# A change to a kernel

A Trainium2 kernel in Tile. Each change is traced through the code before it is run; then its result is given, and at the end why.

## The inputs

From the reference program:

~~~python
D_MODEL = 1024
BATCH = 1
SEQ = 1024
DEPTH = 1
D_MIX = D_MODEL
D_POOL = D_MIX // 2
POOL_WINDOWS = (2, 4, 8, 16)
N_POOL_GROUPS = len(POOL_WINDOWS)
POOL_GROUP = D_POOL // N_POOL_GROUPS
HEAD_DIM = 64
D_ATTN = D_MIX - D_POOL
N_HEADS = D_ATTN // HEAD_DIM
N_KV_HEADS = 2
GQA_GROUP = N_HEADS // N_KV_HEADS
D_KV = N_KV_HEADS * HEAD_DIM
WINDOW = 128
BLOCK = 128
IN_WIDTHS = (D_POOL, D_POOL, D_ATTN, D_KV, D_KV, D_ATTN)
D_IN = sum(IN_WIDTHS)
EPS = 1e-6
NEG_INF = -1e30
kernel_name = "hybrid_pool_swa_sink_parallel_heads"
_drawn_inputs = setup_inputs
def setup_inputs(seed: int = 0) -> dict:
    key = jax.random.key(seed)
    ks = jax.random.split(key, 9)
    x = jax.random.normal(ks[0], (BATCH, SEQ, D_MODEL), jnp.float32)
    w_in = jax.random.normal(ks[1], (DEPTH, D_MODEL, D_IN), jnp.float32) * D_MODEL ** -0.5
    pool_w = jax.random.normal(ks[2], (DEPTH, N_POOL_GROUPS, POOL_GROUP, POOL_GROUP), jnp.float32) * POOL_GROUP ** -0.5
    pool_scale = 1.0 + 0.1 * jax.random.normal(ks[3], (DEPTH, D_POOL), jnp.float32)
    attn_sinks = 0.5 * jax.random.normal(ks[4], (DEPTH, N_HEADS), jnp.float32)
    w_out = jax.random.normal(ks[5], (DEPTH, D_MIX, D_MODEL), jnp.float32) * D_MIX ** -0.5
    norm_pre = 1.0 + 0.1 * jax.random.normal(ks[6], (DEPTH, D_MODEL), jnp.float32)
    norm_post = 1.0 + 0.1 * jax.random.normal(ks[7], (DEPTH, D_MODEL), jnp.float32)
    return {"x": x, "w_in": w_in, "pool_w": pool_w, "pool_scale": pool_scale,
            "attn_sinks": attn_sinks, "w_out": w_out, "norm_pre": norm_pre, "norm_post": norm_post}
def setup_inputs(seed=0):
    import zlib
    import numpy as np
    out = dict(_drawn_inputs(seed))
    spreads = {}
    factors = {'attn_sinks': 5.971}
    for name, (base, spread) in spreads.items():
        noise = np.random.default_rng([zlib.crc32(name.encode()), seed]).standard_normal(out[name].shape)
        drawn = base * np.exp(spread * noise) if base else spread * noise
        out[name] = __import__('jax').numpy.asarray(drawn.astype(out[name].dtype))
    for name, factor in factors.items():
        out[name] = (out[name] * factor).astype(out[name].dtype)
    return out
~~~

## The kernel

This version passes the check below.

~~~python
from contextlib import ExitStack
from itertools import chain
import concourse.bass as bass
import concourse.tile as tile
from concourse import mybir
from concourse._compat import with_exitstack
from concourse.masks import make_identity
F16 = mybir.dt.float16
F32 = mybir.dt.float32
BF16 = mybir.dt.bfloat16
I32 = mybir.dt.int32
U16 = mybir.dt.uint16
AF = mybir.ActivationFunctionType
ALU = mybir.AluOpType
ENG = mybir.EngineType
AX = mybir.AxisListType
PSUM = bass.MemoryType.PSUM
P = 128
S = 1024
D = 1024
KT = D // P
NB = S // P
HD = 64
EPS = 1e-6
NEG = -1e30
WINDOWS = (2, 4, 8, 16)
PAD = 8
EXP_MASK = 0x7F800000
@with_exitstack
def trunk(ctx: ExitStack, tc, x, w_in, pool_w, pool_scale, attn_sinks, w_out, norm_pre, norm_post, out):
    nc = tc.nc
    x = x[0]
    out = out[0]
    w_in = w_in[0].rearrange("(kt p) n -> p kt n", p=P)
    w_out = w_out[0]
    const = ctx.enter_context(tc.tile_pool(name="const", bufs=1))
    big = ctx.enter_context(tc.tile_pool(name="big", bufs=1))
    wst = ctx.enter_context(tc.tile_pool(name="wst", bufs=3))
    t4 = ctx.enter_context(tc.tile_pool(name="t4", bufs=6))
    small = ctx.enter_context(tc.tile_pool(name="small", bufs=4))
    att = tc.alloc_tile_pool(name="att", bufs=1)
    ps_acc = ctx.enter_context(tc.tile_pool(name="ps_acc", bufs=3, space=PSUM))
    ps_sc = ctx.enter_context(tc.tile_pool(name="ps_sc", bufs=2, space=PSUM))
    ps_tr = ctx.enter_context(tc.tile_pool(name="ps_tr", bufs=2, space=PSUM))
    ps_pv = ctx.enter_context(tc.tile_pool(name="ps_pv", bufs=1, space=PSUM))
    def col(name, bufs=None):
        return small.tile([P, 1], F32, tag=name, name=name, bufs=bufs)
    def work(name, n=S):
        t = t4.tile([P, PAD + S], F32, tag="t4", name=name)
        return t[:, :n]
    def half_of(half):
        return slice(half * 512, (half + 1) * 512)
    def block_of(n):
        return slice(n * P, (n + 1) * P)
    def pow2_of(absmax, p, s, e=14):
        nc.vector.tensor_scalar(
            p.bitcast(I32), absmax.bitcast(I32), EXP_MASK, None, op0=ALU.bitwise_and
        )
        nc.vector.tensor_scalar(p, p, 2.0**-40, 2.0**-e, op0=ALU.max, op1=ALU.mult)
        nc.vector.reciprocal(s, p)
    def all_max(m):
        a = col("amall")
        nc.gpsimd.partition_all_reduce(a, m, P, bass.bass_isa.ReduceOp.max)
        return a
    def absmax(src, m=None):
        axis = AX.X if len(src.shape) == 2 else AX.XY
        m = col("am") if m is None else m
        nc.vector.tensor_reduce(m, src, axis=axis, op=ALU.max, apply_absolute_value=True)
        return m
    def abssum(src, junk):
        m = col("as")
        nc.scalar.activation(junk.bitcast(BF16), src, AF.Abs, accum_out=m)
        return m
    def split(src, s, hi, lo):
        nc.scalar.activation(hi, src, AF.Copy, scale=s)
        nc.vector.scalar_tensor_tensor(lo, src, s, hi, op0=ALU.mult, op1=ALU.subtract)
    x_tiles = {}
    def load_x(tt):
        t = work(f"x{tt}")
        nc.sync.dma_start(t, x[block_of(tt), :])
        x_tiles[tt] = t
    def cols_of(kind, c):
        if kind == "u":
            return [(c * P, P)]
        if kind == "pg":
            return [(512 + c * P, P)]
        if kind == "q":
            return [(1024 + c * HD, HD), (1024 + 256 + c * HD, HD)]
        if kind == "k":
            return [(1536, P)]
        if kind == "v":
            return [(1664, P)]
        return [(1792 + c * HD, HD), (1792 + 256 + c * HD, HD)]
    raws = {}
    def load_w(ch, t=None):
        if t is None:
            t = wst.tile([P, KT, P], F32, tag="wraw", name="wraw", bufs=2)
        else:
            t = t.rearrange("p (kt n) -> p kt n", n=P)
        o = 0
        for c0, n in cols_of(*ch):
            nc.sync.dma_start(t[:, :, o : o + n], w_in[:, :, c0 : c0 + n])
            o += n
        raws[ch] = t
    order = (
        [("v", 0), ("k", 0)]
        + [("q", c) for c in range(4)]
        + [("u", c) for c in range(4)]
        + [("pg", c) for c in range(4)]
        + [("ag", c) for c in range(4)]
    )
    load_x(0)
    load_w(order[0])
    gk = const.tile([P, KT], F32, name="gk")
    nc.scalar.dma_start(gk, norm_pre[0].rearrange("(kt p) -> p kt", p=P))
    load_x(1)
    load_x(2)
    load_w(order[1])
    load_x(3)
    gkmax = const.tile([P, 1], F32, name="gkmax")
    nc.vector.tensor_reduce(gkmax, gk, axis=AX.X, op=ALU.max, apply_absolute_value=True)
    ident = const.tile([P, P], F32, name="ident")
    make_identity(nc, ident)
    warm = const.tile([P, 512], F16, name="warm")
    nc.vector.memset(warm, 0.0)
    def warm_up(n):
        t = ps_pv.tile([P, 512], F32, tag="pv", name="warmed")
        for _ in range(n):
            nc.tensor.matmul(t, warm[:, :P], warm, start=True, stop=True)
    mhalf = const.tile([P, 1], F32, name="mhalf")
    nc.gpsimd.memset(mhalf, -0.5)
    hT = big.tile([P, 2, KT, S], F16, tag="hT", name="hT")
    cat = big.tile([P, KT, S], F32, name="cat")
    kst = att.tile([P, 2, 2, S], F16, name="kst")
    qst = att.tile([P, 8, S], F16, name="qst")
    wo = big.tile([P, 2, KT, D], F16, name="wo")
    vst = att.tile([P, 2, NB, P], F16, name="vst")
    whl = {}
    wp = {}
    def bound_w(ch, w=None):
        raw = raws[ch]
        if w is None:
            w = wst.tile([P, 2, KT, P], F16, tag="whl", name="whl")
        whl[ch] = w
        m = absmax(raw) if ch[0] in ('k',) else abssum(raw, w[:, 0])
        b = col("wb")
        nc.vector.tensor_tensor(b, m, gkmax, op=ALU.mult)
        return b
    def gain_w(ch, dst, eng, k0, k1):
        r = raws[ch][:, k0:k1, :]
        g = gk[:, k0:k1].unsqueeze(2).broadcast_to(list(r.shape))
        eng.tensor_tensor(dst[:, k0:k1, :], r, g, op=ALU.mult)
    def scale_w(ch, a, e=14):
        p = col("wp", bufs=8)
        s = col("ws")
        pow2_of(a, p, s, e)
        wp[ch] = p
        return s
    def split_w(ch, s):
        split(raws.pop(ch), s, whl[ch][:, 0], whl[ch][:, 1])
    def prep_w(ch):
        b = bound_w(ch)
        gain_w(ch, raws[ch], nc.gpsimd, 0, KT)
        split_w(ch, scale_w(ch, all_max(b)))
    def unscale(ch):
        u = col("wu", bufs=4)
        nc.vector.tensor_scalar(u, wp[ch], 2.0**-9, None, op0=ALU.mult)
        return u
    rstds = {}
    h_tiles = {}
    def norm_scan(tt):
        junk = t4.tile([P, 1024], BF16, tag="gt", name="junk", bufs=2)
        ss = col("ss")
        nc.scalar.activation(junk, x_tiles[tt], AF.Square, accum_out=ss)
        ms = col("ms")
        nc.vector.tensor_scalar(
            ms, ss, 2.0**-18 / D, 2.0**-18 * EPS, op0=ALU.mult, op1=ALU.add
        )
        rstd = col("rstd")
        nc.gpsimd.tensor_tensor(rstd, ms, mhalf, op=ALU.pow)
        rstds[tt] = rstd
    def norm_scale(tt):
        h = work(f"h{tt}")
        xt, rstd = x_tiles.pop(tt), rstds.pop(tt)
        a, b = half_of(0), half_of(1)
        nc.vector.tensor_scalar(h[:, a], xt[:, a], rstd, None, op0=ALU.mult)
        nc.gpsimd.tensor_tensor(h[:, b], xt[:, b], rstd.broadcast_to([P, 512]), op=ALU.mult)
        h_tiles[tt] = h
    def norm_dma(tt):
        xt, rstd = x_tiles.pop(tt), rstds.pop(tt)
        t = t4.tile([P, 2 * (PAD + S)], F16, tag="t4", name=f"hl{tt}")
        hl = t[:, : 2 * S].rearrange("p (a d) -> p a d", a=2)
        split(xt, rstd, hl[:, 0], hl[:, 1])
        nc.sync.dma_start_transpose(
            hT[:, :, :, block_of(tt)].rearrange("p a k t -> p (a k) t"), t[:, : 2 * S]
        )
    def norm_flip(tt, b):
        pool, tag = ((ps_tr, "tr"), (ps_sc, "sc"))[b]
        tp = pool.tile([P, 512], F32, tag=tag, name="tp")
        for i in range(4):
            nc.tensor.transpose(tp[:, block_of(i)], h_tiles[tt][:, block_of(4 * b + i)], ident)
        tv = tp.rearrange("p (i t) -> p i t", t=P)
        ks = slice(4 * b, 4 * b + 4)
        hi = hT[:, 0, ks, block_of(tt)]
        nc.scalar.copy(hi, tv)
        nc.vector.tensor_tensor(hT[:, 1, ks, block_of(tt)], tv, hi, op=ALU.subtract)
    PASSES = ((0, 0), (0, 1), (1, 0))
    DOWN = 2.0**-19
    def v_tile(tt):
        w = whl[("v", 0)]
        pv = ps_acc.tile([P, 512], F32, tag="acc", name="pv")
        n = 0
        for a, b in PASSES:
            for k in range(KT):
                nc.tensor.matmul(
                    pv[:, :P], hT[:, b, k, block_of(tt)], w[:, a, k, :],
                    start=n == 0, stop=n == 3 * KT - 1,
                )
                n += 1
        split(pv[:, :P], DOWN, vst[:, 0, tt, :], vst[:, 1, tt, :])
    def proj(ch, half):
        w = whl[ch]
        acc = ps_acc.tile([P, 512], F32, tag="acc", name="acc")
        n = 0
        for k in range(KT):
            for a, b in PASSES:
                nc.tensor.matmul(
                    acc, w[:, a, k, :], hT[:, b, k, half_of(half)],
                    start=n == 0, stop=n == 3 * KT - 1,
                )
                n += 1
        return acc
    halves = (slice(0, HD), slice(HD, P))
    def finish_k(acc, half):
        hs = half_of(half)
        for kv in range(2):
            own, other = halves[kv], halves[1 - kv]
            split(acc[own], DOWN, kst[own, 0, kv, hs], kst[own, 1, kv, hs])
            for part in range(2):
                nc.vector.tensor_copy(kst[other, part, kv, hs], kst[own, part, kv, hs])
    def finish_q(c, acc, half):
        hs = half_of(half)
        for kv in range(2):
            own, other = halves[kv], halves[1 - kv]
            split(acc[own], DOWN, qst[own, 2 * c + kv, hs], qst[other, 2 * c + kv, hs])
    vo = const.tile([P, 1], F32, name="vo")
    ku = const.tile([P, 1], F32, name="ku")
    qu = const.tile([P, 4], F32, name="qu")
    def scale_v():
        nc.vector.tensor_scalar(vo, wp[("v", 0)], 2.0**-2, None, op0=ALU.mult)
    def scale_k():
        nc.vector.tensor_scalar(ku, wp[("k", 0)], 2.0**20 * HD**-0.5, None, op0=ALU.mult)
    def scale_q(c):
        nc.vector.tensor_scalar(qu[:, c : c + 1], wp[("q", c)], ku, None, op0=ALU.mult)
    KH = KT // 2
    tsum = wo.rearrange("p a k d -> p (a k d)").rearrange(
        "p (i a k t) -> p i a k t", i=4, a=2, k=KH
    )
    def part_of_cat(r0, i=2):
        t = cat[:, r0 : r0 + 2, :].rearrange("p r t -> p (r t)").bitcast(F16)
        return t.rearrange("p (i a k t) -> p i a k t", i=i, a=2, t=P)
    def right_sums(t, ha1, ha2, hb1, hb2, engines=(nc.vector,) * 4):
        t1, t2, t3, t4_ = t
        e1, e2, e3, e4 = engines
        e1.tensor_tensor(t1, ha2, ha1, op=ALU.subtract)
        e3.tensor_tensor(t3, hb2, ha2, op=ALU.subtract)
        e2.tensor_tensor(t2, hb2, t1, op=ALU.subtract)
        e4.tensor_tensor(t4_, hb1, t2, op=ALU.subtract)
    def token_sums(n):
        right_sums(
            [tsum[:, i, :, :, block_of(n)] for i in range(4)],
            *(
                hT[:, :, kh * KH : (kh + 1) * KH, th * 512 + n * P : th * 512 + (n + 1) * P]
                for kh in range(2) for th in range(2)
            ),
        )
    def left_sums(w, s):
        s1, s2, s3, s4 = (s[:, i] for i in range(4))
        w1a, w1b, w2a, w2b = (c[:, :, kh * KH : (kh + 1) * KH] for c in w for kh in range(2))
        nc.vector.tensor_tensor(s1, w2a, w2b, op=ALU.add)
        nc.vector.tensor_tensor(s2, s1, w1a, op=ALU.subtract)
        nc.vector.tensor_tensor(s3, w1a, w2a, op=ALU.subtract)
        nc.vector.tensor_tensor(s4, w1b, s2, op=ALU.subtract)
    def operands(w, s, right, t):
        def wk(c, kh):
            return lambda a, k: w[c][:, a, kh * KH + k, :]
        def sk(i):
            return lambda a, k: s[:, i, a, k, :]
        def hk(kh, th):
            return lambda a, k: right[:, a, kh * KH + k, half_of(th)]
        def tk(i):
            return lambda a, k: t[:, i, a, k, :]
        def high(c, th):
            return [(w[c][:, 0, k, :], right[:, 0, k, half_of(th)]) for k in range(KT)]
        def cross(left, right):
            return [(left(a, k), right(1 - a, k)) for a in range(2) for k in range(KH)]
        return wk, sk, hk, tk, high, cross
    def products(acc, pairs):
        for i, (a, b) in enumerate(pairs):
            nc.tensor.matmul(acc, a, b, start=i == 0, stop=i == len(pairs) - 1)
    def scale_pair(chs, bounds):
        b = col("wb")
        nc.vector.tensor_tensor(b, *bounds, op=ALU.max)
        s = scale_w(chs[0], all_max(b), 12)
        wp[chs[1]] = wp[chs[0]]
        return s
    def prep_pair(chs, w):
        bounds = [bound_w(ch, t) for ch, t in zip(chs, w)]
        for ch in chs:
            gain_w(ch, raws[ch], nc.gpsimd, 0, KT)
        s = scale_pair(chs, bounds)
        for ch in chs:
            split_w(ch, s)
    def pair(w, s, y, scale, pushes=()):
        wk, sk, hk, tk, high, cross = operands(w, s, hT, tsum)
        n = [0]
        def mm(pairs):
            if n[0] in pushes:
                push_attention()
            pool, tag = ((ps_acc, "acc"), (ps_tr, "tr"))[n[0] % 2]
            n[0] += 1
            acc = pool.tile([P, 512], F32, tag=tag, name="pacc")
            products(acc, pairs)
            return acc
        def copy(dst, acc):
            nc.scalar.activation(dst, acc, AF.Copy, scale=scale)
        def add(dst, acc, src):
            nc.vector.scalar_tensor_tensor(dst, acc, scale, src, op0=ALU.mult, op1=ALU.add)
        y11, y12, y21, y22 = (c[:, half_of(th)] for c in y for th in range(2))
        copy(y12, mm(cross(wk(0, 0), hk(0, 0))))
        add(y11, mm(high(0, 0) + cross(wk(0, 1), hk(1, 0))), y12)
        copy(y22, mm(high(1, 1)))
        copy(y21, mm(high(1, 0) + cross(wk(1, 1), tk(3))))
        add(y12, mm(cross(sk(1), tk(1))), y12)
        v_ = t4.tile([P, 512], F32, tag="gt", name="v", bufs=2)
        add(v_, mm(cross(sk(2), tk(2))), y12)
        nc.gpsimd.tensor_tensor(y21, y21, v_, op=ALU.add)
        nc.gpsimd.tensor_tensor(y22, y22, v_, op=ALU.add)
        p5 = t4.tile([P, 512], F32, tag="gt", name="p5", bufs=2)
        copy(p5, mm(cross(sk(0), tk(0))))
        nc.gpsimd.tensor_tensor(y12, y12, p5, op=ALU.add)
        nc.gpsimd.tensor_tensor(y22, y22, p5, op=ALU.add)
        add(y12, mm(high(0, 1) + cross(sk(3), hk(1, 1))), y12)
    sinks = const.tile([P, 8], F32, name="sinks")
    nsinks = const.tile([P, 8], F32, name="nsinks")
    pscale = const.tile([P, 4], F32, name="pscale")
    pw = const.tile([P, 4, P], F32, name="pw")
    post = const.tile([P, D], F32, name="post")
    early = const.tile([P, 1], F32, name="early")
    scales = const.tile([P, NB // 2], F32, name="scales")
    eps_of = const.tile([P, NB // 2, 2], F32, name="eps_of")
    bias = const.tile([P, 8, P], BF16, name="bias")
    bias0 = const.tile([P, 8, P], BF16, name="bias0")
    own_key = const.tile([P, 2, P], BF16, name="own_key")
    invc = const.tile([P, 16], F32, name="invc")
    sinks_r = const.tile([P, 8], F32, name="sinks_r")
    def load_constants():
        nc.sync.dma_start(sinks_r, attn_sinks[0:1, :].partition_broadcast(P))
        nc.sync.dma_start(pscale, pool_scale[0].rearrange("(g p) -> p g", p=P))
        nc.sync.dma_start(pw, pool_w[0].rearrange("g c d -> c g d"))
        nc.sync.dma_start(post, norm_post[0:1, :].partition_broadcast(P))
    def constants():
        nc.gpsimd.tensor_copy(
            sinks.rearrange("p (c kv) -> p c kv", kv=2),
            sinks_r.rearrange("p (kv c) -> p c kv", kv=2),
        )
        nc.gpsimd.tensor_scalar(nsinks, sinks, -1.0, 0.0, op0=ALU.mult, op1=ALU.add)
        cnt = const.tile([P, 16], F32, name="cnt")
        nc.gpsimd.iota(
            cnt, [[1, 16]], base=1, channel_multiplier=0, allow_small_or_imprecise_dtypes=True
        )
        nc.vector.reciprocal(invc, cnt)
        nc.gpsimd.memset(own_key, 1.0)
        nc.gpsimd.affine_select(
            own_key, own_key, pattern=[[0, 2], [-1, P]], compare_op=ALU.is_ge, fill=0.0,
            base=0, channel_multiplier=1,
        )
        near = work("near", P)
        far = work("far", P)
        for t, base in ((near, 0), (far, P)):
            nc.gpsimd.iota(
                t, [[-1, P]], base=base, channel_multiplier=1,
                allow_small_or_imprecise_dtypes=True,
            )
        nc.vector.copy_predicated(far, own_key[:, 0, :].bitcast(U16), near)
        for j in range(8):
            h = j // 2 + 4 * (j % 2)
            nc.gpsimd.tensor_scalar(
                bias[:, j, :], far, -(2.0 ** -(h + 1)), 0.0, op0=ALU.mult, op1=ALU.add
            )
        nc.gpsimd.affine_select(
            bias0, bias, pattern=[[0, 8], [-1, P]], compare_op=ALU.is_ge, fill=NEG,
            base=0, channel_multiplier=1,
        )
    att_s = {}
    def scores(n):
        st = att.tile([P, 8, P], F32, tag="st", name="st", bufs=2)
        for c in range(4):
            sc = ps_sc.tile([P, 2, 2, P], F32, tag="sc", name="sc")
            k0 = 0 if n else 1
            for kv in range(2):
                for part in range(2):
                    nc.tensor.matmul(
                        sc[:, kv, k0:, :], qst[:, 2 * c + kv, block_of(n)],
                        kst[:, part, kv, (n - 1 + k0) * P : (n + 1) * P],
                        start=part == 0, stop=part == 1,
                    )
            if n:
                nc.vector.copy_predicated(
                    sc[:, :, 0, :], own_key.bitcast(U16), sc[:, :, 1, :]
                )
            nc.vector.scalar_tensor_tensor(
                st[:, 2 * c : 2 * c + 2, :], sc[:, :, k0, :], qu[:, c : c + 1],
                (bias if n else bias0)[:, 2 * c : 2 * c + 2, :], op0=ALU.mult, op1=ALU.add,
            )
        negm = small.tile([P, 8], F32, tag="negm", name="negm")
        nc.vector.tensor_reduce(negm, st, axis=AX.X, op=ALU.max, negate=True)
        nc.vector.tensor_tensor(negm, negm, nsinks, op=ALU.min)
        sums = small.tile([P, 8], F32, tag="sums", name="sums")
        for j in range(8):
            nc.scalar.activation(
                st[:, j, :], st[:, j, :], AF.Exp, bias=negm[:, j : j + 1],
                accum_out=sums[:, j : j + 1],
            )
        es = small.tile([P, 8], F32, tag="es", name="es")
        nc.vector.tensor_tensor(es, sinks, negm, op=ALU.add)
        nc.scalar.activation(es, es, AF.Exp)
        nc.vector.tensor_tensor(sums, sums, es, op=ALU.add)
        r = small.tile([P, 8], F32, tag="r", name="r")
        nc.vector.reciprocal(r, sums)
        nc.gpsimd.tensor_tensor(st, st, r.unsqueeze(2).broadcast_to([P, 8, P]), op=ALU.mult)
        att_s[n] = st
    att_p = {}
    def transposes(n):
        st = att_s.pop(n)
        ph = att.tile([P, 2, 8, P], F16, tag="ph", name="ph")
        split(st, 4096.0, ph[:, 0], ph[:, 1])
        full = att.tile([P, 2, 8, P], F16, tag="full", name="full")
        nc.sync.dma_start_transpose(
            full.rearrange("p a j t -> p (a j) t"), ph.rearrange("p a j s -> p (a j s)")
        )
        if n == 0:
            att_p[n] = [(0, full)]
            return
        own = att.tile([P, 2, 8, P], F16, tag="own", name="own")
        f, o = (t.rearrange("p a j t -> p (a j) t") for t in (full, own))
        nc.gpsimd.affine_select(
            o, f, pattern=[[0, 16], [1, P]], compare_op=ALU.is_ge, fill=0.0,
            base=0, channel_multiplier=-1,
        )
        nc.gpsimd.affine_select(
            f, f, pattern=[[0, 16], [-1, P]], compare_op=ALU.is_ge, fill=0.0,
            base=-1, channel_multiplier=1,
        )
        att_p[n] = [(n, own), (n - 1, full)]
    def pv_mm(n):
        parts = att_p.pop(n)
        pv = ps_pv.tile([P, 512], F32, tag="pv", name="pvo")
        total = 3 * len(parts)
        i = 0
        for tt, t in parts:
            for a, b in PASSES:
                for kv in range(2):
                    nc.tensor.matmul(
                        pv[kv * HD : (kv + 1) * HD, :],
                        vst[:, a, tt, kv * HD : (kv + 1) * HD], t[:, b, kv::2, :],
                        start=i == 0, stop=i == total - 1,
                    )
                i += 1
        nc.scalar.activation(
            cat[:, 4:8, block_of(n)], pv.rearrange("p (c t) -> p c t", t=P), AF.Copy, scale=vo
        )
    def pool_windows(g, ug):
        w = WINDOWS[g]
        cur = ug
        d = 1
        while d < w:
            nxt = work("win", PAD + S)
            if 2 * d < w:
                nc.gpsimd.memset(nxt[:, :PAD], 0.0)
            eng = nc.vector if g >= 2 else nc.gpsimd
            eng.tensor_tensor(
                nxt[:, PAD:], cur[:, PAD:], cur[:, PAD - d : PAD - d + S], op=ALU.add
            )
            cur = nxt
            d *= 2
        res = work("pooled")
        nc.vector.scalar_tensor_tensor(
            res, cur[:, PAD:], 1.0 / w, ug[:, PAD:], op0=ALU.mult, op1=ALU.subtract
        )
        first = slice(PAD, PAD + w - 1)
        nc.gpsimd.tensor_tensor(cur[:, first], cur[:, first], invc[:, : w - 1], op=ALU.mult)
        nc.gpsimd.tensor_tensor(res[:, : w - 1], cur[:, first], ug[:, first], op=ALU.subtract)
        return res
    def pool_mm(g, res):
        for half in range(2):
            acc = ps_acc.tile([P, 512], F32, tag="acc", name="pacc")
            nc.tensor.matmul(acc, pw[:, g, :], res[:, half_of(half)], start=True, stop=True)
            nc.scalar.activation(
                cat[:, g, half_of(half)], acc, AF.Copy, scale=pscale[:, g : g + 1]
            )
    krow = const.tile([P, KT], F32, name="krow")
    def prep_wo(k):
        raw = work(f"wo{k}")
        if k < 4:
            nc.sync.dma_start(raw, w_out[block_of(k), :])
        else:
            for kv in range(2):
                r0 = 512 + (k - 4 + 4 * kv) * HD
                nc.sync.dma_start(raw[kv * HD : (kv + 1) * HD, :], w_out[r0 : r0 + HD, :])
        s = col("wos")
        m = absmax(raw) if k < 4 else abssum(raw, wo[:, 0, k, :])
        pow2_of(m, krow[:, k : k + 1], s, 12)
        split(raw, s, wo[:, 0, k, :], wo[:, 1, k, :])
    late = {}
    def close_attention():
        att.release()
        lp = ctx.enter_context(tc.tile_pool(name="late", bufs=1, reuse_waits="tile"))
        late["t"] = lp.tile([P, 4, 2, KH, 512], F16, name="wt")
        late["pool"] = lp
    def wo_sums(k):
        right_sums(
            [late["t"][:, i, :, k, :] for i in range(4)],
            *(wo[:, :, kh * KH + k, half_of(th)] for kh in range(2) for th in range(2)),
            engines=(nc.vector, nc.vector, nc.vector, nc.gpsimd),
        )
    out_in = {}
    def pair_of(j):
        return cat[:, :, 2 * j * P : 2 * (j + 1) * P]
    def early_max():
        absmax(pair_of(0)[:, : KT - 1], early)
    def scale_out(j):
        cs = pair_of(j)
        if j == 0:
            m = absmax(cs[:, KT - 1, :])
            nc.vector.tensor_tensor(m, m, early, op=ALU.max)
        else:
            m = absmax(cs)
        s, eps = scales[:, j : j + 1], eps_of[:, j, :]
        pow2_of(all_max(m), col("cp"), s, 12)
        for b in range(2):
            nc.vector.tensor_scalar(eps[:, b : b + 1], s, s, EPS, op0=ALU.mult, op1=ALU.mult)
    def two_prep(j):
        xr = [work(f"xr{2 * j + b}") for b in range(2)]
        for b in range(2):
            nc.sync.dma_start(xr[b], x[block_of(2 * j + b), :])
        cs = pair_of(j)
        if j % 2 == 0:
            c = late["pool"].tile([P, 2, KT, 2 * P], F16, tag="c", name="c")
            sm = late["pool"].tile([P, 4, 2, KH, P], F16, tag="s", name="sm")
        else:
            both = big.tile([P, 2, 2 * KT * P * 2], F16, tag="hT", name="both")
            c = both[:, 0].rearrange("p (a k t) -> p a k t", a=2, k=KT)
            sm = both[:, 1].rearrange("p (i a k t) -> p i a k t", i=4, a=2, k=KH)
        w = [c[:, :, :, block_of(b)] for b in range(2)]
        s, eps = scales[:, j : j + 1], [eps_of[:, j, b : b + 1] for b in range(2)]
        for b in range(2):
            nc.scalar.activation(w[b][:, 0], cs[:, :, block_of(b)], AF.Copy, scale=s)
        out_in[j] = (xr, eps, w, sm)
        yield
        if 2 <= j + 1 < NB // 2:
            scale_out(j + 1)
            yield
        nc.vector.scalar_tensor_tensor(
            c[:, 1], cs, s, c[:, 0], op0=ALU.mult, op1=ALU.subtract
        )
        yield
        left_sums(w, sm)
        yield
    def two_mm(j, nxt):
        xr, eps, w, sm = out_in.pop(j)
        wk, sk, hk, tk, high, cross = operands(w, sm, wo, late["t"])
        def step():
            next(nxt, None)
        def mm(pool, tag, pairs):
            acc = pool.tile([P, 512], F32, tag=tag, name="y")
            products(acc, pairs)
            return acc
        last = j == NB // 2 - 1
        o = [work(f"o{2 * j + b}") for b in range(2)]
        if last:
            yp = late["pool"].tile([P, 2, D], F32, tag="c", name="yp")
        halves_of = [[o[blk][:, half_of(nh)] for nh in range(2)] for blk in range(2)]
        (y11, y12), (y21, y22) = halves_of
        squares, factors = ([], []), {}
        def square(src, blk):
            junk = wst.tile([P, 512], BF16, tag="whl", name="junk")
            q = col("yss")
            nc.scalar.activation(junk, src, AF.Square, accum_out=q)
            squares[blk].append(q)
        def factor(blk):
            for q in squares[blk]:
                nc.vector.scalar_tensor_tensor(
                    eps[blk], q, 1.0 / D, eps[blk], op0=ALU.mult, op1=ALU.add
                )
            factors[blk] = col("yf")
            nc.gpsimd.tensor_tensor(factors[blk], eps[blk], mhalf, op=ALU.pow)
        def finish(blk):
            f = factors[blk]
            for nh in range(2):
                hs = half_of(nh)
                y = halves_of[blk][nh]
                rows = xr[blk][:, hs]
                if last:
                    nc.vector.scalar_tensor_tensor(
                        y, yp[:, blk, hs], f, rows, op0=ALU.mult, op1=ALU.add
                    )
                else:
                    nc.vector.scalar_tensor_tensor(
                        y, y, f, post[:, hs], op0=ALU.mult, op1=ALU.mult
                    )
                    nc.gpsimd.tensor_tensor(y, y, rows, op=ALU.add)
                q = nc.scalar if last and nh == 1 else nc.sync
                q.dma_start(out[block_of(2 * j + blk), hs], y)
        def close(blk, nh, acc):
            y = halves_of[blk][nh]
            add(y, acc, y)
            square(y, blk)
            if last:
                hs = half_of(nh)
                nc.vector.tensor_tensor(yp[:, blk, hs], y, post[:, hs], op=ALU.mult)
        def add(dst, acc, src):
            nc.vector.tensor_tensor(dst, acc, src, op=ALU.add)
        def make_y11():
            return mm(ps_acc, "acc", high(0, 0) + cross(wk(0, 1), hk(1, 0)))
        step()
        a22 = mm(ps_pv, "pv", high(1, 1))
        a11 = None if last else make_y11()
        nc.scalar.copy(y11, mm(ps_acc, "acc", cross(wk(0, 0), hk(0, 0))))
        a6 = mm(ps_acc, "acc", cross(sk(1), tk(1)))
        add(y12, a6, y11)
        step()
        if not last:
            close(0, 0, a11)
        add(y21, mm(ps_tr, "tr", cross(sk(2), tk(2))), y12)
        step()
        nc.scalar.copy(y22, mm(ps_sc, "sc", cross(sk(0), tk(0))))
        eng = nc.vector if last else nc.gpsimd
        eng.tensor_tensor(y12, y12, y22, op=ALU.add)
        eng.tensor_tensor(y22, y22, y21, op=ALU.add)
        step()
        a12 = mm(ps_sc, "sc", high(0, 1) + cross(sk(3), hk(1, 1)))
        close(1, 1, a22)
        close(0, 1, a12)
        if not last:
            factor(0)
            finish(0)
        step()
        a21 = mm(ps_tr, "tr", high(1, 0) + cross(wk(1, 1), tk(3)))
        close(1, 0, a21)
        if last:
            a11 = make_y11()
        factor(1)
        finish(1)
        if last:
            close(0, 0, a11)
            factor(0)
            finish(0)
    v, k = order[:2]
    parts = [part_of_cat(r) for r in (0, 4, 0)]
    sums = [part_of_cat(r, 4) for r in (2, 6, 2, 2)]
    with tc.manual_schedule(engines={ENG.PE, ENG.Activation, ENG.DVE, ENG.Pool, ENG.SP}):
        norm_scan(0)
        norm_scale(0)
        bv = bound_w(v)
        gained = work("gained").rearrange("p (kt n) -> p kt n", n=P)
        gain_w(v, gained, nc.vector, 0, 4)
        av = all_max(bv)
        gain_w(v, gained, nc.gpsimd, 4, KT)
        raws[v] = gained
        sv = scale_w(v, av)
        norm_flip(0, 0)
        norm_flip(0, 1)
        warm_up(10)
        split_w(v, sv)
        norm_scan(1)
        norm_scale(1)
        norm_scan(2)
        flips, ahead = 6, 5
        for tt in range(1, NB):
            if tt + 3 < NB:
                load_x(tt + 3)
            if tt + 2 < NB:
                norm_scan(tt + 2)
            if tt + 1 < NB:
                (norm_scale if tt + 1 < flips else norm_dma)(tt + 1)
            if tt < flips:
                norm_flip(tt, 0)
                norm_flip(tt, 1)
            if tt == 1:
                bk = bound_w(k)
                gain_w(k, raws[k], nc.gpsimd, 0, 4)
            if tt == 2:
                gain_w(k, raws[k], nc.gpsimd, 4, KT)
                ak = all_max(bk)
            if tt == 3:
                sk = scale_w(k, ak)
            if tt == 4:
                split_w(k, sk)
                for j, ch in enumerate(order[2:4]):
                    load_w(ch, cat[:, 4 + j, :])
            if tt == 6:
                bq = [bound_w(ch, parts[0][:, j]) for j, ch in enumerate(order[2:4])]
                for ch in order[2:4]:
                    gain_w(ch, raws[ch], nc.gpsimd, 0, KT)
            if tt <= ahead:
                v_tile(tt - 1)
            if tt == 7:
                ka = proj(k, 0)
                for t in range(ahead, NB):
                    v_tile(t)
                sq = scale_pair(order[2:4], bq)
                for ch in order[2:4]:
                    split_w(ch, sq)
                load_constants()
                scale_k()
                finish_k(ka, 0)
    constants()
    scale_v()
    ATT = [0, 1, 3, 4, 6, 7, 9, 10, 12, 13]
    nblk = [0]
    def push_attention():
        n = nblk[0]
        if n < NB:
            scores(n)
        if 1 <= n <= NB:
            transposes(n - 1)
        if 2 <= n <= NB + 1:
            pv_mm(n - 2)
        nblk[0] += 1
    for n in range(4):
        token_sums(n)
    finish_k(proj(k, 1), 1)
    pooled = []
    for p in range(4):
        chs = order[2 + 2 * p : 4 + 2 * p]
        nxt = order[4 + 2 * p : 6 + 2 * p]
        if p < 3:
            w = parts[p]
            w = [w[:, 0], w[:, 1]]
        else:
            w = [whl[ch] for ch in chs]
        left_sums(w, sums[p])
        for ch in nxt:
            load_w(ch)
        if p < 2:
            prep_pair(nxt, [parts[p + 1][:, j] for j in range(2)])
        elif p == 2:
            prep_pair(nxt, [None, None])
        else:
            prep_w(nxt[0])
        if p < 2:
            for _, c in chs:
                scale_q(c)
            y = [work("yq") for _ in chs]
            pair(w, sums[p], y, 1.0)
            for (_, c), t in zip(chs, y):
                for half in range(2):
                    finish_q(c, t[:, half_of(half)], half)
        else:
            wu = unscale(chs[0])
            ug = [work("ug", PAD + S) for _ in chs]
            for t in ug:
                nc.gpsimd.memset(t[:, :PAD], 0.0)
            pair(w, sums[p], [t[:, PAD:] for t in ug], wu, ((), (), (0, 2, 7), (0, 4, 7))[p])
            for (_, c), t in zip(chs, ug):
                pooled.append((c, pool_windows(c, t)))
            if p == 3:
                for _ in range(2):
                    pool_mm(*pooled.pop(0))
    first = 10
    for i, ch in enumerate(order[first:], start=first):
        kind, c = ch
        if i + 2 < len(order):
            load_w(order[i + 2])
        if i + 1 < len(order):
            prep_w(order[i + 1])
        wu = unscale(ch)
        k = c + (4 if kind == "ag" else 0)
        prep_wo(k)
        if k == 5:
            close_attention()
        for i_k in {5: (0, 1), 6: (2,), 7: (3,)}.get(k, ()):
            wo_sums(i_k)
        for half in range(2):
            if i == len(order) - 1 and half == 1:
                break
            if 2 * i + half - 12 in ATT:
                push_attention()
            acc = proj(ch, half)
            hs = half_of(half)
            if half == 1 and pooled:
                pool_mm(*pooled.pop(0))
            gt = t4.tile([P, 512], F32, tag="gt", name="gt", bufs=2)
            nc.scalar.activation(gt, acc, AF.Silu, scale=wu)
            nc.vector.scalar_tensor_tensor(
                cat[:, k, hs], gt, krow[:, k : k + 1], cat[:, k, hs],
                op0=ALU.mult, op1=ALU.mult,
            )
    early_max()
    with tc.manual_schedule(engines={ENG.DVE}):
        def run(g, n=9):
            for _ in range(n):
                next(g, None)
        scale_out(0)
        run(two_prep(0))
        acc = proj(ch, 1)
        gt = t4.tile([P, 512], F32, tag="gt", name="gt", bufs=2)
        nc.scalar.activation(gt, acc, AF.Silu, scale=wu)
        hs = half_of(1)
        nc.vector.scalar_tensor_tensor(
            cat[:, k, hs], gt, krow[:, k : k + 1], cat[:, k, hs], op0=ALU.mult, op1=ALU.mult
        )
        scale_out(1)
        for j in range(4):
            two = two_prep(j + 1) if j < 3 else iter(())
            two_mm(j, two)
            run(two)
_INS = ["x", "w_in", "pool_w", "pool_scale", "attn_sinks", "w_out", "norm_pre", "norm_post"]
_OUTS = [((1, 1024, 1024), "float32")]
def kernel(**inputs):
    import numpy as _np
    import concourse.bacc as _bacc
    import concourse.tile as _tile
    from concourse import mybir as _mybir
    from concourse.bass_utils import run_bass_kernel_spmd as _run
    nc = _bacc.Bacc("TRN2", target_bir_lowering=False, num_devices=1)
    arrays, args = {}, []
    for name in _INS:
        a = _np.ascontiguousarray(inputs[name])
        arrays[f"in_{name}_dram"] = a
        args.append(
            nc.dram_tensor(
                f"in_{name}_dram", a.shape, _mybir.dt.from_np(a.dtype), kind="ExternalInput"
            ).ap()
        )
    for i, (shape, dtype) in enumerate(_OUTS):
        dt = _mybir.dt.from_np(_np.dtype(dtype))
        args.append(nc.dram_tensor(f"out_{i}_dram", shape, dt, kind="ExternalOutput").ap())
    with _tile.TileContext(nc, schedule_with_timeline_sim=True) as tc:
        trunk(tc, *args)
    r = _run(nc, [arrays], core_ids=[0])
    got = tuple(r.results[0][f"out_{i}_dram"] for i in range(len(_OUTS)))
    return got[0]
~~~

## The check

Each version is built for the chip and then run in the instruction-level simulator with its race detector on. The run must end, and the outputs must be finite and agree with the reference within bounds. A version can fail by a data race, a semaphore race, a deadlock, NaN or inf, wrong values, a read of memory that it has not written, or a refusal by the build. The simulator fills memory that was never written with NaN and refuses most reads of bytes that still belong to an earlier tile. Tile gives a tile its slot at its first write; tiles of one tag take their slots in the order in which the code first writes them, while other ready work may be reordered; a deadlock over slots is found when the kernel is built.

## Change 1, to the kernel above

~~~diff
--- before.py
+++ after.py
@@ -516,26 +516,33 @@
     def close_attention():
         att.release()
         lp = ctx.enter_context(tc.tile_pool(name="late", bufs=1, reuse_waits="tile"))
-        late["t"] = lp.tile([P, 4, 2, KH, 512], F16, name="wt")
+        late["t"] = lp.tile([P, 4, KT, 512], F16, name="wt")
         late["pool"] = lp
     def wo_sums(k):
-        right_sums(
-            [late["t"][:, i, :, k, :] for i in range(4)],
-            *(wo[:, :, kh * KH + k, half_of(th)] for kh in range(2) for th in range(2)),
-            engines=(nc.vector, nc.vector, nc.vector, nc.gpsimd),
-        )
+        t1, t2, t3, t4 = (late["t"][:, i, k, :] for i in range(4))
+        h1, h2 = (wo[:, 0, k, half_of(i)] for i in range(2))
+        l1, l2 = (wo[:, 1, k, half_of(i)] for i in range(2))
+        (nc.gpsimd if k < 8 else nc.vector).tensor_tensor(t1, l2, l1, op=ALU.subtract)
+        nc.vector.tensor_scalar(t2, h2, 2.0**-11, None, op0=ALU.mult)
+        nc.vector.tensor_tensor(t3, t2, l2, op=ALU.subtract)
+        nc.vector.tensor_tensor(t2, t2, t1, op=ALU.subtract)
+        nc.vector.tensor_scalar(t4, t2, 2.0**11, None, op0=ALU.mult)
+        (nc.gpsimd if k < 4 else nc.vector).tensor_tensor(t4, h1, t4, op=ALU.subtract)
     out_in = {}
     def pair_of(j):
         return cat[:, :, 2 * j * P : 2 * (j + 1) * P]
     def early_max():
-        absmax(pair_of(0)[:, : KT - 1], early)
+        junk = wst.tile([P, KT - 1, 2 * P], BF16, tag="whl", name="junk")
+        nc.scalar.activation(junk, pair_of(0)[:, : KT - 1], AF.Abs, accum_out=early)
     def scale_out(j):
         cs = pair_of(j)
         if j == 0:
             m = absmax(cs[:, KT - 1, :])
             nc.vector.tensor_tensor(m, m, early, op=ALU.max)
         else:
-            m = absmax(cs)
+            m = col("am")
+            junk = wst.tile([P, KT, 2 * P], BF16, tag="whl", name="junk")
+            nc.scalar.activation(junk, cs, AF.Abs, accum_out=m)
         s, eps = scales[:, j : j + 1], eps_of[:, j, :]
         pow2_of(all_max(m), col("cp"), s, 12)
         for b in range(2):
@@ -547,11 +554,11 @@
         cs = pair_of(j)
         if j % 2 == 0:
             c = late["pool"].tile([P, 2, KT, 2 * P], F16, tag="c", name="c")
-            sm = late["pool"].tile([P, 4, 2, KH, P], F16, tag="s", name="sm")
+            sm = late["pool"].tile([P, 4, KT, P], F16, tag="s", name="sm")
         else:
             both = big.tile([P, 2, 2 * KT * P * 2], F16, tag="hT", name="both")
             c = both[:, 0].rearrange("p (a k t) -> p a k t", a=2, k=KT)
-            sm = both[:, 1].rearrange("p (i a k t) -> p i a k t", i=4, a=2, k=KH)
+            sm = both[:, 1].rearrange("p (a k t) -> p a k t", a=4, k=KT)
         w = [c[:, :, :, block_of(b)] for b in range(2)]
         s, eps = scales[:, j : j + 1], [eps_of[:, j, b : b + 1] for b in range(2)]
         for b in range(2):
@@ -565,11 +572,24 @@
             c[:, 1], cs, s, c[:, 0], op0=ALU.mult, op1=ALU.subtract
         )
         yield
-        left_sums(w, sm)
+        (h1, l1), (h2, l2) = ((c[:, 0], c[:, 1]) for c in w)
+        s1, s2, s3, s4 = (sm[:, i] for i in range(4))
+        nc.vector.tensor_scalar(s1, l2, 2.0**11, None, op0=ALU.mult)
+        nc.vector.tensor_tensor(s1, s1, h2, op=ALU.add)
+        nc.vector.tensor_tensor(s2, s1, h1, op=ALU.subtract)
+        nc.vector.tensor_tensor(s3, h1, h2, op=ALU.subtract)
+        nc.vector.tensor_scalar(s4, s2, 2.0**-11, None, op0=ALU.mult)
+        nc.vector.tensor_tensor(s4, l1, s4, op=ALU.subtract)
         yield
     def two_mm(j, nxt):
         xr, eps, w, sm = out_in.pop(j)
-        wk, sk, hk, tk, high, cross = operands(w, sm, wo, late["t"])
+        (h1, l1), (h2, l2) = ((c[:, 0], c[:, 1]) for c in w)
+        s1, s2, s3, s4 = (sm[:, i] for i in range(4))
+        t1, t2, t3, t4_ = (late["t"][:, i] for i in range(4))
+        w1, w2 = (wo[:, 0, :, half_of(i)] for i in range(2))
+        l_w1 = wo[:, 1, :, half_of(0)]
+        def over(*pairs):
+            return [(a[:, k, :], b[:, k, :]) for a, b in pairs for k in range(KT)]
         def step():
             next(nxt, None)
         def mm(pool, tag, pairs):
@@ -622,31 +642,31 @@
         def add(dst, acc, src):
             nc.vector.tensor_tensor(dst, acc, src, op=ALU.add)
         def make_y11():
-            return mm(ps_acc, "acc", high(0, 0) + cross(wk(0, 1), hk(1, 0)))
+            return mm(ps_acc, "acc", over((h1, w1), (l1, w1)))
         step()
-        a22 = mm(ps_pv, "pv", high(1, 1))
+        a22 = mm(ps_pv, "pv", over((h2, w2)))
         a11 = None if last else make_y11()
-        nc.scalar.copy(y11, mm(ps_acc, "acc", cross(wk(0, 0), hk(0, 0))))
-        a6 = mm(ps_acc, "acc", cross(sk(1), tk(1)))
+        nc.scalar.copy(y11, mm(ps_acc, "acc", over((h1, l_w1))))
+        a6 = mm(ps_acc, "acc", over((s2, t2)))
         add(y12, a6, y11)
         step()
         if not last:
             close(0, 0, a11)
-        add(y21, mm(ps_tr, "tr", cross(sk(2), tk(2))), y12)
+        add(y21, mm(ps_tr, "tr", over((s3, t3))), y12)
         step()
-        nc.scalar.copy(y22, mm(ps_sc, "sc", cross(sk(0), tk(0))))
+        nc.scalar.copy(y22, mm(ps_sc, "sc", over((s1, t1))))
         eng = nc.vector if last else nc.gpsimd
         eng.tensor_tensor(y12, y12, y22, op=ALU.add)
         eng.tensor_tensor(y22, y22, y21, op=ALU.add)
         step()
-        a12 = mm(ps_sc, "sc", high(0, 1) + cross(sk(3), hk(1, 1)))
+        a12 = mm(ps_sc, "sc", over((h1, w2), (s4, w2)))
         close(1, 1, a22)
         close(0, 1, a12)
         if not last:
             factor(0)
             finish(0)
         step()
-        a21 = mm(ps_tr, "tr", high(1, 0) + cross(wk(1, 1), tk(3)))
+        a21 = mm(ps_tr, "tr", over((h2, w1), (l2, t4_)))
         close(1, 0, a21)
         if last:
             a11 = make_y11()
@@ -780,7 +800,7 @@
         prep_wo(k)
         if k == 5:
             close_attention()
-        for i_k in {5: (0, 1), 6: (2,), 7: (3,)}.get(k, ()):
+        for i_k in {5: (0, 1, 2), 6: (3, 4, 5), 7: (6, 7)}.get(k, ()):
             wo_sums(i_k)
         for half in range(2):
             if i == len(order) - 1 and half == 1:
~~~

### Trace

1. Hunks in order.
 - `late["t"]` goes from `[P, 4, 2, KH, 512]` to `[P, 4, KT, 512]`.
 - `wo_sums(k)` now forms four per-k tiles from `wo[:, 0, k]` and `wo[:, 1, k]`, with two power-of-two rescalings.
 - `early_max` and `scale_out(j>=1)` replace a VectorE max by a ScalarE `Abs` with `accum_out`, writing a `junk` tile of tag `whl`.
 - `sm` becomes `[P, 4, KT, P]`, both in the pool `late` and as a view of `both[:, 1]`.
 - `two_prep` replaces `left_sums` by six VectorE instructions.
 - `two_mm` builds its pairs with `over` in place of `operands`; pools and tags of the accumulators stay.
 - The loop calls `wo_sums` for k = 0..7 in place of 0..3.

2. Sizes. Old `wt`: 4·2·4·512·2 = 32768 bytes per partition; new: 4·8·512·2 = 32768. Old `sm`: 4·2·4·128·2 = 8192; new: 4·8·128·2 = 8192. `both[:, 1]` holds 2·8·128·2 = 4096 elements, and "a=4, k=KT" with t = 128 gives 4·8·128 = 4096. `junk` is 8·256·2 = 4096 bytes, against `whl` 2·8·128·2 = 4096; the `early` one is 3584. No pool grows.

3. Does the new algebra give the same product? Read the cross terms as A = [h1 l1; h2 l2] and B = [lw1 lw2; w1 w2], with the l column multiplied by 2^11 and the w row by 2^-11.
 - Left: S1 = l2·2^11 + h2, S2 = S1 − h1, S3 = h1 − h2, and s4 = l1 − S2·2^-11, which is the Winograd S4 scaled back for use with unscaled w2.
 - Right: `t1` = lw2 − lw1, then t2 = w2·2^-11, `t3` = t2 − lw2, and afterwards t2 = t2 − t1. `t3` is formed before t2 is overwritten, as needed. Last, t4 = w1 − t2·2^11, minus the usual T4 in unscaled form.

4. The four outputs, following `two_mm`.
 - y11 = h1·lw1 copied, then closed with h1·w1 + l1·w1: complete.
 - y12 = S2T2 + y11, where y11 still must be only h1·lw1. `add(y12, a6, y11)` stands before `close(0, 0, a11)`, and in the last trip that close comes at the end. Then y12 takes S1T1 through y22, and closes with h1·w2 + s4·w2. Expanded, P1 + P6 + P5 + P3 is the cross part of block (1,2).
 - y21 = S3T3 + (P1 + P6), taken before y12 gains P5. It closes with h2·w1 + l2·t4, and l2·t4 is −P4. Right sign.
 - y22 = P5 + y21, taken while y21 is P1 + P6 + P7, closed with h2·w2. Complete.
 All signs hold.

5. Do the fp16 ranges hold? `pow2_of(..., 12)` makes scaled values below 2^13. A residual l is then at most 2 (half an ulp of 4), so l·2^11 ≤ 4096. |S1| ≤ 12288, |S2| ≤ 20480, |S3| < 16384. On the right t2·2^11 ≤ 8192 + 8192 and t4 ≤ 24576. All are under 65504, so no inf arises.

6. Are the roundings harmful? An S1 error δ enters S2 as δ and s4 as −δ·2^-11; in y12 it cancels since T1 + T2 = w2·2^-11, and in y22 it leaves δ·w2·2^-11, roughly 2^-22 of the product. An error in t4 multiplies l2, which is itself 2^-11 of h. The dropped l·lw term is of that size already.

7. Does a sum in place of a max push residuals into fp16 subnormals? A sum of absolute values is never below the maximum, so overflow is safe. It spans 8·256 = 2048 elements, so typical gated attention values land near 4 rather than near 2^12. Rows k < 4 carry a `krow` from a row max while k >= 4 carry one from a row sum, about 2^8 larger, so pool values land near 2^-5. Their residuals are near 2^-17 on a grid of 2^-24, an error near 2^-20 of the value. s4 has the same grid. For j = 0, `early` is a sum and row KT−1 is a max; `op=ALU.max` of both still bounds everything. `eps_of` uses the same `s`, so the norm stays scale-consistent. That is small against fp32-like agreement, though the exact bound is not printed.

8. Who writes `wo` before `wo_sums` reads it? Loop i = 10..13 is pg with k = 0..3, i = 14..17 is ag with k = 4..7, and `prep_wo(k)` runs ahead of the calls. k = 5 uses 0, 1, 2; k = 6 uses 3, 4, 5; k = 7 uses 6, 7. Each index is present, and all eight `late["t"]` columns are written before `two_mm(0)`. `close_attention()` stands before the first call, and the last attention push is at 2·i + half − 12 = 13, so i = 12.

9. Shadowed names. `wo_sums` binds a local `t4`, hiding the pool, but calls neither `work` nor the pool itself. `two_mm` uses `t4_` and still reaches the pool through `work`. Every remaining use of `high`, `cross`, `wk`, `sk`, `hk` and `tk` inside `two_mm` is replaced by the diff. Closed.

10. Matmul operands. `h1[:, k, :]` is [128, 128], `w1[:, k, :]` and `t1[:, k, :]` are [128, 512] fp16, and an output is 512 fp32, one bank. `products` sets start on the first and stop on the last of 8 or 16. The order of PSUM tiles per tag is unaltered.

11. Engine rules. The gpsimd subtractions take SBUF fp16 only, so the Trainium skill's ban on PSUM for that engine is not met. VectorE inputs are full 128-partition tiles, all starting at partition 0, so the skill's warning about two inputs from different quadrants is not met. In-place forms (`s1`, `s4`, `t2`, `t4`) use identical patterns for input and output. The Trainium skill warns that consecutive VectorE instructions do not protect a read after write by themselves; these chains s1→s2→s4 and t2→t4 are on tracked tiles, and Tile generates the semaphores, `manual_schedule` fixing only the order.

12. Can the `whl` slots deadlock? The tag has three slots. At `early_max` the weights of ag 3 are still live until `proj(ch, 1)`; the ones of ag 1 and ag 2 have had their last matmuls emitted. The `early` junk needs one slot and is written and released by a single ACTIVATE. `scale_out(0)` uses no junk. `scale_out(1)` comes after `proj(ch, 1)` in the code. `scale_out(2)` and `scale_out(3)` run inside a `step()`, before the squares of that point; each junk tile frees when its own ACTIVATE ends. No junk waits on anything issued later.

13. Cross-engine order in the tail. VectorE is held to code order; its `pow2_of` waits for `all_max`, which waits for the ScalarE sum. `scale_out(1)` reads tokens 256..511, already written by half 0; `scale_out(2)` and `scale_out(3)` read tokens 512 and up, whose last row is written by the gate multiply before `scale_out(1)`. `early` has one writer, the ACTIVATE, and one reader in `scale_out(0)`. No cycle appears.

14. Weighing. Space, names, producers, slots and signs all close. The riskiest new access is the ScalarE `junk` in the shared `whl` tag while ag 3 weights live; it closes because `scale_out(1)` stands after `acc = proj(ch, 1)` and the early one needs only a finished slot. The remaining doubt is precision under the looser sum scaling, estimated near 2^-20. The forecast is that the version passes.

Verdict before the run: it passes the check (chance of passing: 88 in 100).

### Result

The version passed the check.

## Why change 1 passed

A near version read memory that it had not written, or went out of bounds:

~~~text
RuntimeError: Attempt to read data for sbuf tensor wt_2397 (id: 319) accessed memory that's potentially conflicting with
  - qst_113 (line 135, id: 20)
~~~

From that version to this one:

~~~diff
--- before.py
+++ after.py
@@ -533,5 +533,6 @@
         return cat[:, :, 2 * j * P : 2 * (j + 1) * P]
     def early_max():
-        absmax(pair_of(0)[:, : KT - 1], early)
+        junk = wst.tile([P, KT - 1, 2 * P], BF16, tag="whl", name="junk")
+        nc.scalar.activation(junk, pair_of(0)[:, : KT - 1], AF.Abs, accum_out=early)
     def scale_out(j):
         cs = pair_of(j)
@@ -540,5 +541,7 @@
             nc.vector.tensor_tensor(m, m, early, op=ALU.max)
         else:
-            m = absmax(cs)
+            m = col("am")
+            junk = wst.tile([P, KT, 2 * P], BF16, tag="whl", name="junk")
+            nc.scalar.activation(junk, cs, AF.Abs, accum_out=m)
         s, eps = scales[:, j : j + 1], eps_of[:, j, :]
         pow2_of(all_max(m), col("cp"), s, 12)
@@ -798,5 +801,5 @@
         if k == 5:
             close_attention()
-        for i_k in {5: (0, 1), 6: (2,), 7: (3,)}.get(k, ()):
+        for i_k in {5: (0, 1, 2), 6: (3, 4, 5), 7: (6, 7)}.get(k, ()):
             wo_sums(i_k)
         for half in range(2):
~~~

`late["t"]` is now `[P, 4, KT, 512]`. `over` walks `for k in range(KT)`, so each product with `t1`, `t2`, `t3` or `t4_` reads columns 0 to 7. `wo_sums(k)` fills only column k. It could most easily break if the call list kept its old range. The line that keeps it right is `{5: (0, 1, 2), 6: (3, 4, 5), 7: (6, 7)}`: 3 + 3 + 2 = 8 columns, each after its `prep_wo(k)` and all before the first `two_mm`.

The near version kept `{5: (0, 1), 6: (2,), 7: (3,)}`, right only while one call filled both `a` parts of `KH` = 4 columns. Columns 4 to 7 of all four sums, 4·4·512·2 = 16384 of 32768 bytes per partition, were never written. The pool `late` is allocated after `att.release()`, and the message says that the read of `wt` meets bytes of `qst`, a tile of `att`. The instruction is not named; likely it is the `over((s2, t2))` matmul at k = 4, the first product in code order that reads the sums.

The deciding rule, a read of bytes still belonging to an earlier tile, comes from the check and the message. The two `junk` hunks play no part in that message.

The trace in hindsight. Step 8 decided it: "all eight `late["t"]` columns are written before `two_mm(0)`", recounted as 3 + 3 + 2 = 8. Step 14 named the `junk` tile as riskiest; the run of the near version shows the column range to be the nearer break, which step 8 had already closed. Step 11 rests partly on how `manual_schedule` works, which is not printed. The pass settles, for the simulator and the check's bounds, the precision doubt of step 7 and the slot question of step 12. It settles nothing about the chip, where the sum scaling was not run.

To carry over. When a tile's layout changes so that one helper call fills one index where it filled two, recount the indices that the call site passes against the range the consumer loops over, especially where the tile takes over a released pool's bytes.
